# A change to a kernel

A Trainium2 kernel in Tile. Each change is traced through the code before it is run; then its result is given, and at the end why.

## The inputs

From the reference program:

~~~python
D_MODEL = 1024
BATCH = 1
SEQ = 256
DEPTH = 2
N_NSA_HEADS = 8
N_NSA_KV = 2
NSA_GROUP = N_NSA_HEADS // N_NSA_KV
N_SB_HEADS = 4
N_FOX_HEADS = 4
HEAD_DIM = D_MODEL // (N_NSA_HEADS + N_SB_HEADS + N_FOX_HEADS)
MIX_WIDTH = (N_NSA_HEADS + N_SB_HEADS + N_FOX_HEADS) * HEAD_DIM
ROPE_DIM = HEAD_DIM // 4
ROPE_THETA = 500000.0
CMP_BLOCK = 32
CMP_STRIDE = 16
CMP_HIDDEN = HEAD_DIM
SEL_BLOCK = 64
SEL_TOPK = 16
WINDOW = 512
Q_BLOCK = 128
SEL_Q_BLOCK = 32
MEM_LEN = 256
N_MEM_HEADS = 4
MEM_HEAD_DIM = 64
D_FF = 2816
CONV_WIDTH = 3
EPS = 1e-6
NSA_Q = N_NSA_HEADS * HEAD_DIM
NSA_KV = N_NSA_KV * HEAD_DIM
NSA_GATES = 3 * N_NSA_HEADS
SB_W = N_SB_HEADS * HEAD_DIM
FOX_W = N_FOX_HEADS * HEAD_DIM
IN_COLS = NSA_Q + 6 * NSA_KV + NSA_GATES + 3 * SB_W + 3 * FOX_W + N_FOX_HEADS
GRID_W = 64
CTX_LEN = 256
N_MOD = 6
DN_QK_HEADS = 8
DN_V_HEADS = 16
DN_HEAD_DIM = 128
DN_REP = DN_V_HEADS // DN_QK_HEADS
DN_KEY_W = DN_QK_HEADS * DN_HEAD_DIM
DN_CONV = 5
DN_CHUNK = 64
def setup_inputs(seed=0):
    out = dict(first_inputs(seed))
    for name, value in second_inputs(seed + 1).items():
        if name != "x":
            out[name + "_2"] = value
    return out
def setup_inputs(seed=0):
    import zlib
    import numpy as np
    out = dict(_drawn_inputs(seed))
    spreads = {}
    factors = {'norm_mix': 2.997,
     'b_forget': 3.286,
     'cmp_pe_k': 8.0,
     'norm_cross': 8.0,
     'norm_mem': 7.036,
     'conv_b': 4.113,
     'norm1_g_2': 6.154,
     'norm2_g_2': 35.747,
     'final_g_2': 7.392,
     'dn_norm_g_2': 8.0,
     'att_qn_g_2': 8.0,
     'att_kn_g_2': 8.0}
    for name, (base, spread) in spreads.items():
        noise = np.random.default_rng([zlib.crc32(name.encode()), seed]).standard_normal(out[name].shape)
        drawn = base * np.exp(spread * noise) if base else spread * noise
        out[name] = jnp.asarray(drawn.astype(out[name].dtype))
    for name, factor in factors.items():
        out[name] = (out[name] * factor).astype(out[name].dtype)
    return out
~~~

## The kernel

This version passes the check below. Parts that the changes do not touch are left out, as marked.

~~~python
import numpy as np
import concourse.bass as bass
import concourse.bacc as _bacc
import concourse.tile as tile
from concourse import mybir
from concourse._compat import with_exitstack
from concourse.bass_utils import run_bass_kernel_spmd
F32 = mybir.dt.float32
F32R = mybir.dt.float32r
I32 = mybir.dt.int32
U32 = mybir.dt.uint32
AF = mybir.ActivationFunctionType
ALU = mybir.AluOpType
AX = mybir.AxisListType
PSUM = bass.MemoryType.PSUM
DRAM = bass.MemoryType.DRAM
D = 1024
S = 256
# ... lines 19 to 43 left out
def make_consts():
# ... lines 45 to 47 left out
    base, c1, c2, c3 = {}, {}, {}, {}
# ... lines 49 to 55 left out
    for tt in range(2):
# ... lines 57 to 63 left out
    for tt in range(2):
        sl = slice(tt * 128, tt * 128 + 128)
# ... lines 66 to 88 left out
    for tt in range(2):
        sl = slice(tt * 128, tt * 128 + 128)
# ... lines 91 to 93 left out
    for nm, c in (("cst0", base), ("cst1", c1), ("cst2", c2), ("cst3", c3)):
# ... lines 95 to 112 left out
def first_layout(a):
    L = {}
    vp = VecPack()
# ... lines 116 to 124 left out
        for nm in ("k", "v"):
# ... lines 126 to 130 left out
    rows = np.concatenate([np.arange(h * 64, h * 64 + 64) for h in IDX2HEAD] + [np.arange(512, 1024)])
    c2 = [np.arange(512), np.arange(512, 1024)]
    L["w_out"] = np.concatenate([pack(a["w_out"][i][rows], c2) for i in range(2)])
    for nm in ("w_mq", "w_mk"):
# ... lines 135 to 142 left out
        for nm in ("k", "v"):
# ... lines 144 to 153 left out
def second_layout(a):
    L = {}
    vp = VecPack()
# ... lines 157 to 162 left out
    for nm, key in (("dtb", "dn_dt_bias_2"), ("alog", "dn_a_log_2")):
# ... lines 164 to 188 left out
    L["att_kn"] = a["att_kn_g_2"][0]
    L["final_g"] = a["final_g_2"]
    return L, vp.offs
class Env:
    pass
def setup(ctx, tc, aps, voffs):
    E = Env()
    E.nc, E.tc, E.a, E.voffs = tc.nc, tc, aps, voffs
    E.ctx = ctx
    nc = tc.nc
    E.cp = ctx.enter_context(tc.tile_pool(name="const", bufs=1))
    E.wp = E.ps = E.nb = E.wu = None
    E.sp = SPL
    E.cst = {}
    load_const(E, E.cp, "cst0")
    E.ones = E.cp.tile([128, 128], F32, name="ones")
    nc.vector.memset(E.ones, 1.0)
    E.eps = E.cp.tile([128, 1], F32, name="eps")
    nc.vector.memset(E.eps, EPS)
    E.ident = C(E, "ident")
    E.vec = {}
    E.evn = 0
# ... lines 211 to 214 left out
    E.cst[name] = t
def C(E, name):
    k, o, n = COFF[name]
    return E.cst[k][:, o:o + n]
def V(E, pk, name):
    o, n = E.voffs[pk][name]
    return E.vec[pk][:, o:o + n]
def load_vec(E, pool, pk):
    t = pool.tile([128, E.a[pk].shape[1]], F32, name=pk)
    E.nc.scalar.dma_start(t, E.a[pk])
    E.vec[pk] = t
def flat(ap, off, parts, width):
    return bass.AP(tensor=ap.tensor, offset=ap.offset + off, ap=[[width, parts], [1, width]])
def wtile(E, ap, off, kt, width):
    out = []
    per = max(1, E.wu // width)
    tot = kt * width
    k0 = 0
    while k0 < kt:
        n = min(per, kt - k0)
        t = E.wp.tile([128, n * width], F32, name="w", tag="w")
        src = bass.AP(tensor=ap.tensor, offset=ap.offset + off + k0 * width,
                      ap=[[tot, 128], [1, n * width]])
        E.nc.sync.dma_start(t, src)
        out += [t[:, i * width:(i + 1) * width] for i in range(n)]
        k0 += n
    return out
class phase:
    def __init__(self, E, name, wb, side=None, wu=1024, **tags):
        self.wu = wu
        self.E, self.tags, self.name, self.wb, self.side = E, tags, name, wb, side
    def __enter__(self):
        E = self.E
# ... lines 248 to 254 stand in the diff
        if self.tags:
            self.c1.__exit__(*e)
        E.ps, E.wp, E.nb, E.wu = self.old
def bank(E, tag, name):
    return E.ps.tile([128, 512], F32, name=name, tag=tag, bufs=E.nb[tag])
def acc(E, name="acc"):
    return bank(E, "acc", name)
def pst(E, name="ps"):
    return bank(E, "ps", name)
def mm(E, out, lhsT, rhs, start, stop):
    E.nc.tensor.matmul(out, lhsT=lhsT, rhs=rhs, start=start, stop=stop)
def evac(E, out, in_):
    E.evn += 1
    if E.evn % 2:
        E.nc.scalar.copy(out, in_)
    else:
        E.nc.vector.tensor_copy(out, in_)
# ... lines 272 to 284 left out
def rstd(E, pool, x, n, w, name):
    nc = E.nc
    ss = pool.tile([128, n], F32, name=name + "ss", tag="ss")
    for t in range(n):
        sq = pool.tile([128, w], F32, name=name + "sq", tag="sq")
        nc.scalar.activation(sq, x[t], AF.Square, accum_out=ss[:, t:t + 1])
    return rsqrt(E, pool, ss, 1.0 / w, "rs")
def norm_T(E, pool, x, gain, name, shift=None, tag=None, side=None):
    hT = pool.tile([128, 8, 256], F32, name=name, tag=tag or "hT")
    with E.tc.tile_pool(name=name + "n", bufs=1, side=side) as tmp:
        norm_T_(E, tmp, x, gain, name, shift, hT)
    return hT
def norm_T_(E, pool, x, gain, name, shift, hT):
# ... lines 298 to 300 left out
    for t in range(2):
        y = pool.tile([128, D], F32, name=name + "xn", tag="xn", bufs=2)
        nc.vector.tensor_scalar(y, x[t], r[:, t:t + 1], None, op0=ALU.mult)
        xn.append(y)
    for c in range(8):
        if c % 2 == 0:
            p = pst(E)
        o = (c % 2) * 256
        for t in range(2):
            nc.tensor.transpose(p[:, o + t * 128:o + t * 128 + 128], xn[t][:, c * 128:c * 128 + 128], E.ident)
        if shift is None:
# ... lines 312 to 315 left out
        else:
            if c % 2:
                nc.vector.tensor_scalar(hT[:, c], p[:, o:o + 256], gain[:, c:c + 1], shift[:, c:c + 1],
                                        op0=ALU.mult, op1=ALU.add)
            else:
                nc.scalar.activation(hT[:, c], p[:, o:o + 256], AF.Identity, scale=gain[:, c:c + 1],
                                     bias=shift[:, c:c + 1])
def lin_rows(E, hT, w, width, fn):
    kt = len(w)
    p = [acc(E) for _ in range(2)]
    for k in range(kt):
        for tt in range(2):
            mm(E, p[tt][:, :width], hT[:, k, tt * 128:tt * 128 + 128], w[k], k == 0, k == kt - 1)
    for tt in range(2):
        fn(tt, p[tt][:, :width])
def lin_cols(E, hT, ap, off, nt, fn):
    for t in range(nt):
        w = wtile(E, ap, off + t * D * 128, 8, 128)
        o = acc(E)[:, 0:256]
        for k in range(8):
            mm(E, o, w[k], hT[:, k], k == 0, k == 7)
        fn(t, o)
def split(E, P, src, i):
    nc = E.nc
    n = src.shape[-1]
    h = P.tile([128, 512], F32R, name="sh", tag="h")[:, :n]
    l = P.tile([128, 512], F32R, name="sl", tag="l")[:, :n]
    hi, lo = E.sp[i % len(E.sp)]
    if hi:
        nc.vector.tensor_copy(h, src)
    else:
        nc.scalar.copy(h, src)
# ... lines 348 to 357 stand in the diff
            nc.vector.tensor_copy(hi, hT[:, k])
        else:
            nc.scalar.copy(hi, hT[:, k])
        eng = nc.vector if k % 2 else nc.gpsimd
        eng.tensor_tensor(out=lo, in0=hT[:, k], in1=hi.bitcast(F32), op=ALU.subtract)
    return xs
def lin_rows_split(E, P, xs, w, width, fn):
    p = [acc(E) for _ in range(2)]
    for k in range(len(w)):
        h, l = split(E, P, w[k], k)
        for tt in range(2):
            for q, (o, wp) in enumerate(((0, h), (0, l), (256, h))):
                mm(E, p[tt][:, :width], xs[:, k, o + tt * 128:o + tt * 128 + 128], wp[:, :width], k == 0 and q == 0,
                   k == len(w) - 1 and q == 2)
    for tt in range(2):
        fn(tt, p[tt][:, :width])
def lin_cols_split(E, P, xs, ap, off, nt, fn, tag="acc"):
    nc = E.nc
    for t in range(nt):
        p = bank(E, tag, "acs")
        ws = wtile(E, ap, off + t * D * 128, 2, 512)
        for o in (0, 4):
            h, l = split(E, P, ws[o // 4], o // 4)
            for k in range(4):
                c = slice(k * 128, k * 128 + 128)
                mm(E, p, h[:, c], xs[:, o + k], o + k == 0, False)
                mm(E, p[:, 0:256], l[:, c], xs[:, o + k, 0:256], False, o + k == 7)
        s = P.tile([128, 256], F32, name="ssum", tag="s", bufs=2)
        nc.scalar.copy(s, p[:, 256:512])
        nc.vector.tensor_tensor(out=s, in0=p[:, 0:256], in1=s, op=ALU.add)
        fn(t, s)
def softmax_pair(E, pool, logits, causal, rowbias, scale, wts, pv):
# ... lines 390 to 393 left out
    S_ = [pst(E, "S"), pst(E, "S")]
    for tt in range(2):
        for g in range(2):
            o, kl = seg[tt]
            logits(tt, g, S_[g][:, o:o + kl], kl)
    for g in range(2):
        s = S_[g]
        if rowbias is not None:
# ... lines 402 to 404 left out
        if causal:
            d = bass.AP(tensor=s.tensor, offset=s.offset, ap=[list(s.ap[0]), [256, 2], [1, 128]])
            nc.vector.tensor_tensor(out=d, in0=d, in1=C(E, "causal")[:, None, :].to_broadcast([128, 2, 128]),
                                    op=ALU.add)
        m = pool.tile([128, 2], F32, name="mx", tag="mx", bufs=4)
        p = pool.tile([128, 512], F32, name="P", tag="P", bufs=2)
        sm = pool.tile([128, 2], F32, name="sm", tag="sm", bufs=4)
        if not causal:
            nc.vector.tensor_reduce(out=m, in_=s.rearrange("p (t k) -> p t k", t=2), axis=AX.X, op=ALU.max, negate=True)
        for tt in range(2):
# ... lines 415 to 419 left out
        for tt in range(2):
            o, kl = seg[tt]
            nc.scalar.activation(p[:, o:o + kl], s[:, o:o + kl], AF.Exp, bias=m[:, tt:tt + 1], scale=scale,
                                 accum_out=sm[:, tt:tt + 1])
        nc.vector.reciprocal(sm, sm)
        for tt in range(2):
# ... lines 426 to 432 left out
        for src, dst in blocks:
            nc.tensor.transpose(t[:, dst:dst + 128], p[:, src:src + 128], E.ident)
        pt = pool.tile([128, 512], F32, name="PT", tag="PT", bufs=2)
# ... lines 436 to 443 left out
def first_layer(E, i, x, memT_d):
    nc, tc, a = E.nc, E.tc, E.a
    vec = lambda n: V(E, "vec1", n)
    NI = 1024 * 2844
    ctx_pools = []
    with tc.tile_pool(name=f"fl{i}", bufs=1) as P1:
        hT = norm_T(E, P1, x, vec(f"norm_mix{i}"), "hmix")
        ch = [len(c) for c in in_chunks()]
        offs = np.concatenate([[0], np.cumsum(ch)]) * 1024 + i * NI
        oT = P1.tile([128, 8, 256], F32, name="oT")
# ... lines 454 to 456 left out
        gs = P1.tile([128, 2, 24], F32, name="gs")
        PQc = tc.tile_pool(name=f"fq{i}", bufs=1)
        PQ = PQc.__enter__()
# ... lines 460 to 476 left out
        for kv in range(2):
# ... lines 478 to 485 left out
        for tt in range(2):
# ... lines 487 to 517 left out
        kb = PQ.tile([128, 2, 16, 30], F32, name="kb")
        hid_ps = acc(E, "hid")
        for kv, nm in enumerate("kv"):
            pe = vec(f"pe_{nm}{i}")
            for g in range(2):
                src = kd[:, 2 * kv + g]
# ... lines 524 to 543 left out
        P2, WK = P2c.__enter__(), WKc.__enter__()
        ptc = P2.tile([120, 256], F32, name="ptc")
        pT = pst(E)
        for tt in range(2):
# ... lines 548 to 550 left out
            s = WK.tile([128, 8, 15], F32, name="cs")
# ... lines 552 to 566 left out
        for j in range(4):
            o = acc(E, "o")[:, :256]
            mm(E, o, vbd[:, 2 * j:2 * j + 2].rearrange("p h d -> p (h d)"), ptc, True, False)
            for br in range(2):
                kt = qkT[:, 4 + br]
                def logits(tt, g, out, kl):
                    mm(E, out, qkT[g * 64:g * 64 + 64, j, tt * 128:tt * 128 + 128],
                       kt[g * 64:g * 64 + 64, 0:kl], True, True)
# ... lines 575 to 589 left out
        for tt in range(2):
# ... lines 591 to 605 left out
        for tt in range(2):
            nc.tensor.transpose(p2[:4, tt * 128:tt * 128 + 128], cc[:, tt], E.ident)
        nc.vector.tensor_copy(cT, p2[:4, 0:256])
        for pr in range(2):
            o = acc(E, "o")[:, :256]
            Z, L, AT = [], [], []
            for g in range(2):
# ... lines 613 to 623 left out
                nm = C(E, "nstrictT")
# ... lines 625 to 641 left out
        for pr in range(2):
            o = acc(E, "o")[:, :256]
            def logits(tt, g, out, kl):
                hh = 2 * pr + g
                mm(E, out, sT[g * 64:g * 64 + 64, 4 + pr, tt * 128:tt * 128 + 128],
                   sT[g * 64:g * 64 + 64, 6 + pr, 0:kl], True, False)
                mm(E, out, C(E, "nsel")[:4, hh * 128:hh * 128 + 128], cT[:, 0:kl], False, True)
# ... lines 649 to 656 left out
        for n in range(2):
            w = wtile(E, a["w_out"], i * D * D + n * D * 512, 8, 512)
            def fo(tt, p):
# ... lines 660 to 662 left out
    with tc.tile_pool(name=f"fc{i}", bufs=1) as P1, tc.tile_pool(name=f"fcw{i}", bufs=2) as WK:
# ... lines 664 to 672 left out
        hT = norm_T(E, P1, x, vec(f"norm_cross{i}"), "hcr")
        qT = P1.tile([128, 2, 256], F32, name="qT")
        lin_cols(E, hT, a["w_mq"], i * D * 256, 2, lambda t, p: evac(E, qT[:, t], p))
        oT = P1.tile([128, 2, 256], F32, name="oTc")
        for pr in range(2):
            o = acc(E, "o")[:, :256]
            def logits(tt, g, out, kl):
                mm(E, out, qT[g * 64:g * 64 + 64, pr, tt * 128:tt * 128 + 128], kmT[g * 64:g * 64 + 64, pr], True, True)
# ... lines 681 to 692 left out
    with tc.tile_pool(name=f"ff{i}", bufs=1) as P1, tc.tile_pool(name=f"ffw{i}", bufs=3) as WK, \
            tc.tile_pool(name=f"ffs{i}", bufs=FB) as PU:
        hT = norm_T(E, P1, x, vec(f"norm_ffn{i}"), "hff")
# ... lines 696 to 743 left out
def bcast_row(E, pool, ap, n, name):
    t = pool.tile([128, n], F32, name=name)
    E.nc.scalar.dma_start(t, bass.AP(tensor=ap.tensor, offset=ap.offset, ap=[[0, 128], [1, n]]))
    return t
# ... lines 748 to 752 left out
def load_rows(E, pool, ap, name):
    x = []
    for t in range(2):
        xt = pool.tile([128, D], F32, name=f"{name}{t}")
        E.nc.scalar.dma_start(xt, ap[t * 128:t * 128 + 128])
        x.append(xt)
    return x
def first_block(E, pool, dram):
    nc, tc, a = E.nc, E.tc, E.a
    x = load_rows(E, pool, a["x"], "x")
    with tc.tile_pool(name="fb", bufs=1) as PB:
# ... lines 764 to 766 left out
        with tc.tile_pool(name="mem", bufs=1) as PM:
# ... lines 768 to 786 left out
        with tc.tile_pool(name="ffn", bufs=1) as PF:
# ... lines 788 to 790 left out
def ada(E, i, t=None, chunks=range(12), side=None):
# ... lines 792 to 795 left out
    with E.tc.tile_pool(name=f"ada{i}{chunks[0]}", bufs=1, side=side) as P:
# ... lines 797 to 810 left out
def ada_gain(E, t, par, st, g, name):
    nc = E.nc
    o = E.cp.tile([128, 8], F32, name=name)
    nc.vector.scalar_tensor_tensor(out=o, in0=t[:, (par + 1) * 8:(par + 2) * 8, st], scalar=1.0, in1=g,
                                   op0=ALU.add, op1=ALU.mult)
    sh = E.cp.tile([128, 8], F32, name=name + "s")
    nc.vector.tensor_copy(sh, t[:, par * 8:par * 8 + 8, st])
    return o, sh
def ada_row(E, pool, t, par, st, name):
    row = pool.tile([128, D], F32, name=name)
    for h in range(2):
        p = pst(E)
        for c in range(4):
            col = t[:, par * 8 + h * 4 + c, st:st + 1]
            mm(E, p[:, c * 128:c * 128 + 128], col.to_broadcast([128, 128]), E.ident, True, True)
        evac(E, row[:, h * 512:h * 512 + 512], p)
    return row
CH_TILE = (0, 1, 1, 0)
POS = (0, 2, 3, 1)
def dn_gates(E, P1, hT, side=None):
    nc, tc, a = E.nc, E.tc, E.a
    vec = lambda n: V(E, "vec2", n)
    G_ = Env()
    for n in ("beta", "nbeta", "bdec", "neG", "eGs", "g", "G"):
        setattr(G_, n, P1.tile([128, 4, 16], F32, name=n))
    G_.egl = P1.tile([128, 4, 2, 16], F32, name="egl")
    beta, g, G = G_.beta, G_.g, G_.G
    with tc.tile_pool(name="dng", bufs=1, side=side) as PA:
# ... lines 839 to 894 left out
        self.E, self.name, self.side, self.tags = E, name, side, tags
    def __enter__(self):
        E = self.E
        self.old = E.ps, E.nb
        self.c = E.tc.tile_pool(name=self.name, bufs=1, space=PSUM, side=self.side)
        E.ps, E.nb = self.c.__enter__(), self.tags
    def __exit__(self, *e):
        self.c.__exit__(*e)
        self.E.ps, self.E.nb = self.old
def deltanet(E, x, A, B, gate, St_d, fresh, nm, side=None):
    nc, tc = E.nc, E.tc
    with tc.tile_pool(name=nm + "p", bufs=1, side=side) as P1:
        load_const(E, P1, "cst2")
        hT = norm_T(E, P1, x, A, "hdn", shift=B, side=side)
        with tc.tile_pool(name=nm + "s", bufs=1, side=side) as PS, tc.tile_pool(name=nm + "w", bufs=2, side=side) as WK, \
# ... lines 910 to 912 left out
def dn_groups(E, P1, x, gate, St_d, fresh, hT, PG, PS, WK, PD, side):
    nc, tc, a = E.nc, E.tc, E.a
    vec = lambda n: V(E, "vec2", n)
# ... lines 916 to 918 left out
        krow = PG.tile([128, 2, 4, 128], F32, name="krow")
# ... lines 920 to 958 left out
                    rows = krow[:, ti] if kind else WK.tile([128, 4, 128], F32, name="qrow", bufs=1)
# ... lines 960 to 993 left out
    def mats(gi, kq, qkT, N):
# ... lines 995 to 1030 left out
        R = PS.tile([128, 32, 32], F32, name="R", tag="t4", bufs=3)
# ... lines 1032 to 1076 left out
    def scan(gi, kq, krow, vrow, qkT, Rc):
# ... lines 1078 to 1082 left out
        for s in range(4):
            ti, sg = CH_TILE[s], s // 2
            zero = fresh and s == 0
            last = s == 3 and not fresh
            for qh in range(4):
# ... lines 1088 to 1090 left out
                X = vrow[:, ti, hs]
                if not zero:
                    kqb = bank(E, "kq", "kq")
                    X = WK.tile([128, 2, 128], F32, name="X")
# ... lines 1095 to 1159 left out
    def output(gi, ob, sz):
        for tt in range(2):
            for hg in range(2):
                o = ob[:, tt, hg * 4:hg * 4 + 4]
                r = rstd(E, WK, [o[:, e] for e in range(4)], 4, 128, "on")
                pt = pst(E)
# ... lines 1166 to 1169 left out
                for j, c in enumerate(((3, 0), (2, 1))[tt]):
                    sl = (slice(None), slice(hg * 4, hg * 4 + 4), slice(c * 64, c * 64 + 64))
                    nc.vector.scalar_tensor_tensor(out=sz[sl], in0=pv[:, :, j * 64:j * 64 + 64], scalar=vec("dng"),
                                                   in1=sz[sl], op0=ALU.mult, op1=ALU.mult)
        for n in range(2):
            w = wtile(E, a["dn_w_out"], (n * 2 + gi) * D * 512, 8, 512)
            def fo(tt, p):
                y = WK.tile([128, 512], F32, name="yo", bufs=1)
                nc.vector.tensor_tensor(out=y, in0=p, in1=g1[:, n * 512:n * 512 + 512], op=ALU.mult)
                sl = x[tt][:, n * 512:n * 512 + 512]
                nc.gpsimd.tensor_tensor(out=sl, in0=sl, in1=y, op=ALU.add)
            lin_rows(E, sz, w, 512, fo)
    G_ = dn_gates(E, P1, hT, side)
# ... lines 1183 to 1191 left out
    g1 = gate()
# ... lines 1193 to 1197 left out
def peer_route(E, P, WK, i, lin, order=(0, 1)):
# ... lines 1199 to 1208 left out
        for tt in order:
# ... lines 1210 to 1224 left out
    for tt in order:
# ... lines 1226 to 1229 left out
        for h in range(8):
# ... lines 1231 to 1233 left out
            c1 = cand[:, h]
            nc.vector.max(out=best[:, h, 0:8], in_=c1)
            nc.vector.max_index(out=pos[:, h, 0:8], in_max=best[:, h, 0:8], in_values=c1)
            c2 = WK.tile([128, 256], F32, name="c2")
# ... lines 1238 to 1241 left out
        for c in range(2):
# ... lines 1243 to 1258 left out
            nc.vector.tensor_reduce(out=r.rearrange("p h a -> p (h a)"), in_=cand.rearrange("p h (a b) -> p (h a) b", a=16),
                                    axis=AX.X, op=ALU.add)
# ... lines 1261 to 1268 left out
        sm = WK.tile([128, 8], F32, name="gsm")
# ... lines 1270 to 1273 left out
def peer_prep(E, P, i, x, A, B, h_d, rt, nm, side=None):
    nc, tc = E.nc, E.tc
    hT = norm_T(E, P, x, A, "hp", shift=B, side=side)
# ... lines 1277 to 1284 left out
    with tc.tile_pool(name=nm + "w", bufs=2, side=side) as WK:
        for t, (idx, gate, _) in enumerate(peer_route(E, P, WK, i, lambda *z: lin_cols(E, hT, *z))):
            nc.gpsimd.tensor_copy(rt[t][0], idx)
            nc.gpsimd.tensor_copy(rt[t][1], gate.rearrange("p h a -> p (h a)"))
def gather_dot(E, P, R, ix, gt, h_d, c):
# ... lines 1290 to 1292 left out
    for k in range(128):
# ... lines 1294 to 1296 left out
        nc.vector.scalar_tensor_tensor(out=g, in0=g, scalar=1.0, in1=h, op0=ALU.mult, op1=ALU.mult,
                                       accum_out=c[:, k:k + 1])
# ... lines 1299 to 1312 left out
class Dense:
    def __init__(self, E, P, i, xs):
        self.E, self.i, self.xs = E, i, xs
        self.sl = P.tile([128, 3, 256], F32, name="sl")
        self.iota = P.tile([128, 128], F32, name="iota")
        E.nc.gpsimd.iota(self.iota, pattern=[[1, 128]], base=0, channel_multiplier=0,
                         allow_small_or_imprecise_dtypes=True)
    def prep(self, P, PU, nm):
        E, nc, tc = self.E, self.E.nc, self.E.tc
        with tc.tile_pool(name=nm + "w", bufs=2) as WK:
            fl = lambda t: t.rearrange("p h a -> p (h a)")
            lin = lambda *z: lin_cols_split(E, PU, self.xs, *z, tag="y")
            for t, (idx, gate, idf) in enumerate(peer_route(E, P, WK, self.i, lin)):
                p = pst(E)
                for j, src in enumerate((idf[0], idf[1], gate)):
                    nc.tensor.transpose(p[:, j * 128:j * 128 + 128], fl(src), E.ident)
                nc.scalar.copy(self.sl[:, :, t * 128:t * 128 + 128], p[:, 0:384].rearrange("p (j t) -> p j t", j=3))
    def g(self, c):
        return self.G[c // 64][:, c % 64]
    def up(self, c, PU, n):
        E, nc, a = self.E, self.E.nc, self.E.a
        p = bank(E, "y", "au")
        for o in (0, 4):
            ut = E.wp.tile([128, 512], F32, name="ut", tag="w")
            nc.sync.dma_start(ut, a["peer_ut"][self.i, c, :, o:o + 4].rearrange("p k e -> p (k e)"))
            h, l = split(E, PU, ut, o // 4)
            for k in range(4):
                e = slice(k * 128, k * 128 + 128)
                mm(E, p, h[:, e], self.xs[:, o + k], o + k == 0, False)
                mm(E, p[:, 0:256], l[:, e], self.xs[:, o + k, 0:256], False, o + k == 7)
        g = self.g(c)
        cf = PU.tile([128, 256], F32, name="cf", tag="cf", bufs=2)
        nc.scalar.copy(cf, p[:, 256:512])
# ... lines 1346 to 1351 left out
    def spread(self, WK, t, n):
        E, nc = self.E, self.E.nc
        L = WK.tile([128, 4, 128], F32, name="ohl", bufs=OB)
        R = WK.tile([128, 4, 128], F32, name="ohr", bufs=OB)
        col = lambda j: self.sl[:, j, t:t + 4, None].to_broadcast([128, 4, 128])
        for j in range(4):
            nc.scalar.activation(L[:, j], self.iota, AF.Abs, bias=self.sl[:, 1, t + j:t + j + 1], scale=-1.0)
        nc.scalar.activation(L, L, AF.Relu, scale=-1.0, bias=1.0)
        nc.vector.tensor_tensor(out=R, in0=self.iota[:, None, :].to_broadcast([128, 4, 128]), in1=col(0),
                                op=ALU.is_equal)
        nc.gpsimd.tensor_tensor(out=R, in0=R, in1=col(2), op=ALU.mult)
        p = bank(E, "gp", "gp")
# ... lines 1364 to 1366 left out
        for h in range(2):
# ... lines 1368 to 1370 left out
            if m:
                nc.vector.tensor_tensor(out=g[:, :, 0:m], in0=ph[:, :, 0:m], in1=g[:, :, 0:m], op=ALU.mult)
            if m < 64:
                nc.scalar.copy(g[:, :, m:64], ph[:, :, m:64])
    def up_spread(self, PU, WK):
        for c in range(N0):
            self.up(c, PU, 0)
        c = N0
        for t in range(0, 256, 4):
            self.spread(WK, t, c)
            if t % (4 * GR) == 4 * GR - 4:
                self.up(c, PU, t + 4)
# ... lines 1383 to 1392 stand in the diff
            nc.vector.tensor_tensor(out=gs[:, 1], in0=g, in1=gs[:, 0].bitcast(F32), op=ALU.subtract)
            r = self.i * 16384 + c * 128
            for n in range(2):
                vt = E.wp.tile([128, 512], F32, name="vt", tag="w")
                nc.sync.dma_start(vt, a["peer_v"][r:r + 128, n * 512:n * 512 + 512])
                h, l = split(E, PV, vt, n)
# ... lines 1399 to 1405 stand in the diff
            for n in range(2):
                cs = slice(n * 512, n * 512 + 512)
                o = WK.tile([128, 512], F32, name="yo", tag="h")
                nc.vector.tensor_tensor(out=o, in0=self.y[t][n], in1=g2[:, cs], op=ALU.mult)
                nc.vector.tensor_tensor(out=x[t][:, cs], in0=x[t][:, cs], in1=o, op=ALU.add)
def peer_in(E, x, A, B, nm):
    Pc = E.tc.tile_pool(name=nm + "s", bufs=1, side="right")
    P = Pc.__enter__()
# ... lines 1414 to 1420 stand in the diff
        PUc = tc.tile_pool(name=nm + "u", bufs=HB, side="right")
        PU = PUc.__enter__()
        M = Dense(E, PW, i, xs)
        with tc.tile_pool(name=nm + "G", bufs=1) as PG:
            M.G = [PG.tile([128, 64, 256], F32, name="G0")]
            with tc.tile_pool(name=nm + "r", bufs=1) as P:
                sp, E.sp = E.sp, SPQ
                M.prep(P, PU, nm)
                E.sp = sp
            if bg is not None:
                z = PW.tile([128, 1], F32, name="z")
                nc.vector.tensor_scalar(z, M.sl[:, 0, 255:256], 0.0, 0.0, op0=ALU.is_ge, op1=ALU.mult)
            with tc.tile_pool(name=nm + "H", bufs=1) as PH:
                M.G.append(PH.tile([128, 64, 256], F32, name="G1"))
                with tc.tile_pool(name=nm + "k", bufs=2) as WK:
                    M.up_spread(PU, WK)
# ... lines 1437 to 1448 stand in the diff
FB = 4
SPL, SPF = ((0, 0), (1, 1)), ((0, 0), (0, 1))
# ... lines 1451 to 1523 stand in the diff
                t = pst(E)
# ... lines 1525 to 1542 stand in the diff
    nc.gpsimd.memset(E.cs, 0.0)
    nc.scalar.activation(E.cs[:, :, 0], V(E, "vec2", "c"), AF.Silu)
    nc.scalar.activation(E.cs[:, :, 1], V(E, "vec2", "cc"), AF.Silu)
@with_exitstack
def build(ctx, tc, aps, out, voffs):
    E = setup(ctx, tc, aps, voffs)
    nc, a = E.nc, aps
    vec = lambda n: V(E, "vec2", n)
    load_vec(E, E.cp, "vec2")
    second_cond(E)
    dram = ctx.enter_context(tc.tile_pool(name="spill", bufs=1, space=DRAM))
    St_d = dram.tile([128, 4096], F32, name="St_d")
    xc_d, hc_d, yc_d, x_d = (dram.tile([256, D], F32, name=n) for n in ("xc_d", "hc_d", "yc_d", "x_d"))
# ... lines 1556 to 1559 left out
    DNB = dict(acc=2, ps=3, kq=1, tx=1, su=1)
    with tc.tile_pool(name="ctxp", bufs=1, side="right") as PC, phase(E, "pc", 4, side="right", **DNB), \
            tc.tile_pool(name="stc", bufs=1, side="right") as PS:
        xc = load_rows(E, PC, a["ctx"], "xc")
        m0 = ada(E, 0, None, range(4), side="right")
        A, B = ada_gain(E, m0, 0, 1, vec("n10"), "a1c")
        def gate():
            ada(E, 0, m0, range(4, 12), side="right")
            return ada_row(E, PS, m0, 2, 1, "g1c")
        deltanet(E, xc, A, B, gate, St_d, True, "dc", side="right")
        store(xc_d, xc)
    PBc = tc.tile_pool(name="bg", bufs=1, side="right")
    PB = PBc.__enter__()
    rt = [(PB.tile([128, 128], I32, name=f"ix{t}"), PB.tile([128, 128], F32, name=f"gt{t}")) for t in range(2)]
    with phase(E, "pq", 4, side="right", acc=1, ps=1), tc.tile_pool(name="cp", bufs=1, side="right") as P:
        A, B = ada_gain(E, m0, 3, 1, vec("n20"), "a2c")
        peer_prep(E, P, 0, load_rows(E, P, xc_d, "xcl"), A, B, hc_d, rt, "pc", side="right")
    with tc.tile_pool(name="xres", bufs=1) as PX:
        E.sp = SPF
        with phase(E, "pf", 8, acc=2, ps=4):
            x = first_block(E, PX, dram)
        E.sp = SPL
        with tc.tile_pool(name="ga", bufs=GA, side="right") as R:
            c = [PB.tile([128, 128], F32, name=f"co{t}") for t in range(2)]
            gather_dot(E, PB, R, *rt[0], hc_d[0:128], c[0])
            gather_sum(E, PB, R, rt[0][0], c[0], yc_d[0:128])
            gather_dot(E, PB, R, *rt[1], hc_d[128:256], c[1])
            nc.sync.dma_start(ix_d, rt[1][0])
            nc.sync.dma_start(co_d, c[1])
        PBc.__exit__(None, None, None)
        A, B = ada_gain(E, m0, 0, 0, vec("n10"), "a1l")
        with phase(E, "pl", 4, **DNB), tc.tile_pool(name="stl", bufs=1) as PS:
            m1 = []
            def gate():
                m1.append(ada(E, 1))
                return ada_row(E, PS, m0, 2, 0, "g1l")
            deltanet(E, x, A, B, gate, St_d, False, "dl")
        m1 = m1[0]
        A, B = ada_gain(E, m0, 3, 0, vec("n20"), "a2l0")
        pi = peer_in(E, x, A, B, "p0")
        store(x_d, x)
    def bg(R, z):
        ix, c = R.tile([128, 128], I32, name="ixl", bufs=1), R.tile([128, 128], F32, name="col", bufs=1)
        nc.sync.dma_start(ix, ix_d)
        nc.sync.dma_start(c, co_d)
# ... lines 1605 to 1631 stand in the diff
        gf = bcast_row(E, P, a["final_g"], D, "gf")
        final_norm(E, P, x, gf, "fin")
        for t in range(2):
            nc.sync.dma_start(out[t * 128:t * 128 + 128], x[t])
def kernel(**inputs):
    a = {k: np.asarray(v) for k, v in inputs.items()}
    L, vo = {}, {}
    l1, vo["vec1"] = first_layout(a)
    l2, vo["vec2"] = second_layout(a)
    L.update(l1)
    L.update(l2)
    L.update(CONSTS)
    nc = _bacc.Bacc("TRN2", target_bir_lowering=False, num_devices=1)
# ... lines 1645 to 1650 left out
    out = nc.dram_tensor("out_0_dram", (S, D), F32, kind="ExternalOutput").ap()
# ... lines 1652 to 1654 left out
    return r.results[0]["out_0_dram"].reshape(1, S, D)
~~~

## The check

Each version is built for the chip and then run in the instruction-level simulator with its race detector on. The run must end, and the outputs must be finite and agree with the reference within bounds. A version can fail by a data race, a semaphore race, a deadlock, NaN or inf, wrong values, a read of memory that it has not written, or a refusal by the build. The simulator fills memory that was never written with NaN and refuses most reads of bytes that still belong to an earlier tile. Tile gives a tile its slot at its first write; tiles of one tag take their slots in the order in which the code first writes them, while other ready work may be reordered; a deadlock over slots is found when the kernel is built. The race detector takes semaphore waits and drains, with what follows from them, as order. Queue order serves between TensorE's matmuls and transposes, except in the row-tile case below; on another engine it does not order a compute instruction's write after an earlier compute instruction's read, whatever the distance. It also counts as data races, when nothing orders them, two engines on one PSUM bank and 32-partition quadrant, reads included; two matmuls from different row tiles of one tiling mode into one bank and quadrant; and two Pool instructions in which different Q7 cores both read or both write the same 16 partitions, the cores being counted from each operand's start partition. A wait on an engine's compute instruction covers its earlier compute instructions. Most reads of SBUF or PSUM bytes last written under another tensor's name are refused, padding included.

## Change 1, to the kernel above

~~~diff
--- before.py
+++ after.py
@@ -248,7 +248,9 @@
         self.old = (E.ps, E.wp, E.nb, E.wu)
         self.c1 = E.tc.tile_pool(name=self.name + "ps", bufs=1, space=PSUM, side=self.side)
         self.c2 = E.tc.tile_pool(name=self.name + "wt", bufs=self.wb, side=self.side)
-        E.ps, E.wp, E.nb, E.wu = (self.c1.__enter__() if self.tags else None), self.c2.__enter__(), self.tags, self.wu
+        E.wp, E.wu = self.c2.__enter__(), self.wu
+        if self.tags:
+            E.ps, E.nb = self.c1.__enter__(), self.tags
     def __exit__(self, *e):
         E = self.E
         self.c2.__exit__(*e)
@@ -348,10 +350,11 @@
     eng = nc.vector if lo else nc.gpsimd
     eng.tensor_tensor(out=l, in0=src, in1=h.bitcast(F32), op=ALU.subtract)
     return h, l
-def split_x(E, P, hT, name):
+def split_x(E, P, hT, name, xs=None):
     nc = E.nc
     n = hT.shape[1]
-    xs = P.tile([128, n, 512], F32R, name=name)
+    if xs is None:
+        xs = P.tile([128, n, 512], F32R, name=name)
     for k in range(n):
         hi, lo = xs[:, k, 0:256], xs[:, k, 256:512]
         if k % 2:
@@ -1383,10 +1386,12 @@
                 c += 1
         for c in range(c, 128):
             self.up(c, PU, 256)
-    def down(self, PV):
+    def down(self, PV, cs, first, last):
         E, nc, a = self.E, self.E.nc, self.E.a
-        self.y = y = [[bank(E, "y", "y") for _ in range(2)] for _ in range(2)]
-        for c in range(128):
+        if first == cs[0]:
+            self.y = [[bank(E, "y", "y") for _ in range(2)] for _ in range(2)]
+        y = self.y
+        for c in cs:
             g = self.g(c)
             gs = PV.tile([128, 2, 256], F32R, name="gs", bufs=4)
             nc.scalar.copy(gs[:, 0], g)
@@ -1399,7 +1404,7 @@
                 for t in range(2):
                     for gp, vp in ((0, h), (0, l), (1, h)):
                         mm(E, y[t][n], gs[:, gp, t * 128:t * 128 + 128], vp,
-                           c == 0 and gp == 0 and vp is h, c == 127 and gp == 1)
+                           c == first and gp == 0 and vp is h, c == last and gp == 1)
     def finish(self, WK, x, g2):
         nc = self.E.nc
         for t in range(2):
@@ -1414,7 +1419,7 @@
     with phase(E, nm + "q", 1, ps=4), E.tc.tile_pool(name=nm + "l", bufs=1) as PL:
         xs = split_x(E, P, norm_T(E, PL, x, A, "hp", shift=B), "xs")
     return Pc, xs
-def lat_peer(E, i, Pc, xs, g2f, nm, out, bg=None):
+def lat_peer(E, i, Pc, xs, g2f, nm, out, bg=None, mid=None):
     nc, tc = E.nc, E.tc
     with phase(E, nm, UB, wu=512, **DPS), tc.tile_pool(name=nm + "x", bufs=1) as PW, \
             tc.tile_pool(name=nm + "b", bufs=GB) as PB:
@@ -1437,12 +1442,17 @@
                 PUc.__exit__(None, None, None)
                 Pc.__exit__(None, None, None)
                 x = out()
-                with tc.tile_pool(name=nm + "v", bufs=VB, side="right") as PV, \
-                        tc.tile_pool(name=nm + "e", bufs=1, side="right") as PE:
-                    M.down(PV)
-                    M.finish(PV, x, g2f(PE))
-        if bg is not None:
-            bg(PB, z)
+                PVc = tc.tile_pool(name=nm + "v", bufs=VB, side="right")
+                PV = PVc.__enter__()
+                M.down(PV, range(64, 128), 64, 63)
+                if bg is not None:
+                    bg(PB, z)
+            if mid is not None:
+                mid()
+            with tc.tile_pool(name=nm + "e", bufs=1) as PE:
+                M.down(PV, range(64), 64, 63)
+                M.finish(PV, x, g2f(PE))
+            PVc.__exit__(None, None, None)
     return x
 SPQ = ((0, 0), (0, 0))
 SPLIT_FFN = (True, True)
@@ -1451,73 +1461,125 @@
 UB, HB, VB, OB, N0, GR, GB = 5, 5, 5, 2, 56, 1, 2
 GA = 6
 DPS = dict(acc=1, ps=1, gp=2, y=4)
-def head_norm_rope(E, WK, src, nh, g, tt, rope, dst):
+def rope_gain(E, P, tt, g, name):
     nc = E.nc
-    sq = WK.tile([128, nh, 128], F32, name="hsq")
-    ss = WK.tile([128, nh], F32, name="hss")
-    nc.vector.tensor_tensor(out=sq, in0=src, in1=src, op=ALU.mult)
-    nc.vector.tensor_reduce(out=ss, in_=sq, axis=AX.X, op=ALU.add)
+    c = P.tile([128, 128], F32, name=f"{name}c{tt}")
+    s = P.tile([128, 128], F32, name=f"{name}s{tt}")
+    nc.gpsimd.tensor_tensor(out=c, in0=C(E, f"ac{tt}"), in1=g, op=ALU.mult)
+    two = lambda t: t.rearrange("p (d two) -> p d two", two=2)
+    for o in range(2):
+        nc.gpsimd.tensor_tensor(out=two(s)[:, :, o], in0=two(C(E, f"as{tt}"))[:, :, o], in1=two(g)[:, :, 1 - o],
+                                op=ALU.mult)
+    return c, s
+def head_norm(E, WK, src, nh, dst):
+    nc = E.nc
+    ss = WK.tile([128, 2, nh], F32, name="hss")
+    rows = []
+    for tt in range(2):
+        r = WK.tile([128, nh, 128], F32, name="hrw", bufs=2)
+        nc.scalar.copy(r.rearrange("p h d -> p (h d)"), src[tt])
+        for h in range(nh):
+            q = WK.tile([128, 128], F32, name="hsq")
+            nc.scalar.activation(q, r[:, h], AF.Square, accum_out=ss[:, tt, h:h + 1])
+        rows.append(r)
     ss = rsqrt(E, WK, ss, 1.0 / 128, "hn")
+    for tt in range(2):
+        dst(tt, rows[tt], ss[:, tt])
+def head_rope(E, WK, rows, r, nh, gcs):
+    nc = E.nc
+    gc, gs = gcs
+    y = WK.tile([128, nh, 128], F32, name="hry")
+    sw = WK.tile([128, nh, 128], F32, name="hsw")
+    nc.vector.tensor_tensor(out=y, in0=rows, in1=gc[:, None, :].to_broadcast([128, nh, 128]), op=ALU.mult)
+    s4 = lambda t: t.rearrange("p h (d two) -> p h d two", two=2)
+    sn = gs.rearrange("p (d two) -> p d two", two=2)
+    for o in range(2):
+        nc.gpsimd.tensor_tensor(out=s4(sw)[:, :, :, o], in0=s4(rows)[:, :, :, 1 - o],
+                                in1=sn[:, None, :, o].to_broadcast([128, nh, 64]), op=ALU.mult)
+    nc.vector.tensor_tensor(out=y, in0=y, in1=sw, op=ALU.add)
+    nc.vector.tensor_tensor(out=y, in0=y, in1=r[:, :, None].to_broadcast([128, nh, 128]), op=ALU.mult)
+    return y
+def heads_T(E, y, nh, dst):
+    pt = pst(E)
     for h in range(nh):
-        nc.vector.scalar_tensor_tensor(out=sq[:, h], in0=src[:, h], scalar=ss[:, h:h + 1], in1=g,
-                                       op0=ALU.mult, op1=ALU.mult)
-    if not rope:
-        nc.gpsimd.tensor_copy(dst, sq)
-        return
-    b3 = lambda n: C(E, n)[:, None, :].to_broadcast([128, nh, 128])
-    nc.vector.tensor_tensor(out=dst, in0=sq, in1=b3(f"ac{tt}"), op=ALU.mult)
-    sw = WK.tile([128, nh, 128], F32, name="hsw")
-    s4 = lambda t: t.rearrange("p h (d two) -> p h d two", two=2)
-    sn = C(E, f"as{tt}").rearrange("p (d two) -> p d two", two=2)
-    for o in range(2):
-        nc.gpsimd.tensor_tensor(out=s4(sw)[:, :, :, o], in0=s4(sq)[:, :, :, 1 - o],
-                                in1=sn[:, None, :, o].to_broadcast([128, nh, 64]), op=ALU.mult)
-    nc.vector.tensor_tensor(out=dst, in0=dst, in1=sw, op=ALU.add)
-def att_kv(E, P, WK, hT, kT, v, kb0, kn, rope):
-    nc = E.nc
-    w = wtile(E, E.a["att_w_in"], 2 * D * 512, 8, 512)
-    def f(tt, p):
-        k = WK.tile([128, 2, 128], F32, name="krow")
-        evac(E, v[:, kb0 + tt], p[:, 256:512])
-        kr = WK.tile([128, 2, 128], F32, name="kraw")
-        nc.scalar.copy(kr.rearrange("p h d -> p (h d)"), p[:, 0:256])
-        head_norm_rope(E, WK, kr, 2, kn, tt, rope, k)
-        pt = pst(E)
-        for g in range(2):
-            nc.tensor.transpose(pt[:, g * 128:g * 128 + 128], k[:, g], E.ident)
-        evac(E, kT[:, :, (kb0 + tt) * 128:(kb0 + tt) * 128 + 128], pt[:, 0:256].rearrange("p (g t) -> p g t", g=2))
-    lin_rows(E, hT, w, 512, f)
-def attention(E, xl, Al, Bl, hcT, g1, kT, v, kn, qn):
+        E.nc.tensor.transpose(pt[:, h * 128:h * 128 + 128], y[:, h], E.ident)
+    evac(E, dst, pt[:, :nh * 128].rearrange("p (h t) -> p h t", h=nh))
+def ctx_keys(E, PK, g2, A, B, xc_d, yc_d, kn):
+    nc, tc = E.nc, E.tc
+    kT = PK.tile([128, 2, 256], F32, name="kTc")
+    v = PK.tile([128, 2, 256], F32, name="vc")
+    with tc.tile_pool(name="ck", bufs=1) as P1, phase(E, "ckp", 4):
+        with tc.tile_pool(name="cx", bufs=1) as PX:
+            xc = load_rows(E, PX, xc_d, "xcr")
+            yc = load_rows(E, PX, yc_d, "ycr")
+            g2 = g2(PX)
+            for t in range(2):
+                nc.gpsimd.tensor_tensor(out=yc[t], in0=yc[t], in1=g2, op=ALU.mult)
+                nc.gpsimd.tensor_tensor(out=xc[t], in0=xc[t], in1=yc[t], op=ALU.add)
+            hT = norm_T(E, P1, xc, A, "hc", shift=B)
+        w = wtile(E, E.a["att_w_in"], 2 * D * 512, 8, 512)
+        p = [bank(E, "gp", "kv") for _ in range(2)]
+        for k in range(8):
+            for tt in range(2):
+                mm(E, p[tt], hT[:, k, tt * 128:tt * 128 + 128], w[k], k == 0, k == 7)
+        for tt in range(2):
+            evac(E, v[:, tt], p[tt][:, 256:512])
+        def dst(tt, rows, r):
+            for h in range(2):
+                nc.vector.scalar_tensor_tensor(out=rows[:, h], in0=rows[:, h], scalar=r[:, h:h + 1], in1=kn,
+                                               op0=ALU.mult, op1=ALU.mult)
+            heads_T(E, rows, 2, kT[:, :, tt * 128:tt * 128 + 128])
+        head_norm(E, P1, [q[:, 0:256] for q in p], 2, dst)
+    return kT, v
+def attention(E, xl, A, B, g1, kc, vc):
     nc, tc, a = E.nc, E.tc, E.a
-    with tc.tile_pool(name="atp", bufs=1) as P, tc.tile_pool(name="atw", bufs=2) as WK:
-        hT = norm_T(E, P, xl, Al, "hat", shift=Bl)
-        att_kv(E, P, WK, hT, kT, v, 2, kn, True)
+    with tc.tile_pool(name="atp", bufs=1) as P, tc.tile_pool(name="atw", bufs=2) as WK, \
+            tc.tile_pool(name="ats", bufs=4) as PU:
+        xs = P.tile([128, 8, 512], F32R, name="xs")
+        kT = P.tile([128, 2, 256], F32, name="kTl")
+        v = P.tile([128, 2, 256], F32, name="vl")
         qT = P.tile([128, 8, 256], F32, name="qT")
+        with tc.tile_pool(name="ath", bufs=1) as PH:
+            hT = norm_T(E, PH, xl, A, "hat", shift=B)
+            split_x(E, P, hT, "xs", xs)
+        def rows(n, nh, gcs, dst):
+            w = wtile(E, a["att_w_in"], n * D * 512, 8, 512)
+            p = []
+            lin_rows_split(E, PU, xs, w, 512, lambda tt, q: p.append(q))
+            if n == 2:
+                for tt in range(2):
+                    evac(E, v[:, tt], p[tt][:, 256:512])
+            head_norm(E, WK, [q[:, 0:nh * 128] for q in p], nh,
+                      lambda tt, x, r: heads_T(E, head_rope(E, WK, x, r, nh, gcs[tt]), nh,
+                                               dst[:, :, tt * 128:tt * 128 + 128]))
+        rows(2, 2, E.kg, kT)
         for n in range(2):
-            w = wtile(E, a["att_w_in"], n * D * 512, 8, 512)
-            def f(tt, p):
-                qr = WK.tile([128, 4, 128], F32, name="qraw")
-                evac(E, qr.rearrange("p h d -> p (h d)"), p)
-                q = WK.tile([128, 4, 128], F32, name="qrow")
-                head_norm_rope(E, WK, qr, 4, qn, tt, True, q)
-                pt = pst(E)
-                for h in range(4):
-                    nc.tensor.transpose(pt[:, h * 128:h * 128 + 128], q[:, h], E.ident)
-                evac(E, qT[:, n * 4:n * 4 + 4, tt * 128:tt * 128 + 128], pt.rearrange("p (h t) -> p h t", h=4))
-            lin_rows(E, hT, w, 512, f)
-        oT = P.tile([128, 8, 256], F32, name="oT")
+            rows(n, 4, E.qg, qT[:, n * 4:n * 4 + 4])
+        os = P.tile([128, 8, 512], F32R, name="xs")
         sc = 128.0 ** -0.5
+        def logits(h):
+            S_ = []
+            for tt in range(2):
+                s = bank(E, "S", "S")
+                q = qT[:, h, tt * 128:tt * 128 + 128]
+                mm(E, s[:, 0:256], q, kc[:, h // 4], True, True)
+                mm(E, s[:, 256:512], q, kT[:, h // 4], True, True)
+                S_.append(s)
+            return S_
+        nxt = logits(0)
         for h in range(8):
             g = h // 4
+            S_ = nxt
+            if h < 7:
+                nxt = logits(h + 1)
             pt = WK.tile([128, 4, 256], F32, name="apt")
             for tt in range(2):
-                s = acc(E, "S")
-                mm(E, s, qT[:, h, tt * 128:tt * 128 + 128], kT[:, g], True, True)
-                m = WK.tile([128, 1], F32, name="am")
+                s = S_[tt]
+                m = WK.tile([128, 1], F32, name="am", bufs=4)
                 nc.vector.tensor_reduce(out=m, in_=s, axis=AX.X, op=ALU.max, negate=True)
                 nc.vector.tensor_scalar(m, m, sc, None, op0=ALU.mult)
-                p = WK.tile([128, 512], F32, name="ap")
-                sm = WK.tile([128, 1], F32, name="asm")
+                p = WK.tile([128, 512], F32, name="ap", bufs=4)
+                sm = WK.tile([128, 1], F32, name="asm", bufs=4)
                 nc.scalar.activation(p, s, AF.Exp, bias=m, scale=sc, accum_out=sm)
                 nc.vector.reciprocal(sm, sm)
                 nc.vector.tensor_scalar(p, p, sm, None, op0=ALU.mult)
@@ -1525,18 +1587,19 @@
                 for kb in range(4):
                     nc.tensor.transpose(t[:, kb * 128:kb * 128 + 128], p[:, kb * 128:kb * 128 + 128], E.ident)
                 evac(E, pt[:, :, tt * 128:tt * 128 + 128], t.rearrange("p (k q) -> p k q", k=4))
-            o = acc(E, "o")
+            o = acc(E, "o")[:, 0:256]
             for kb in range(4):
-                mm(E, o[:, 0:256], v[:, kb, g * 128:g * 128 + 128], pt[:, kb], kb == 0, kb == 3)
-            evac(E, oT[:, h], o[:, 0:256])
+                mm(E, o, (vc, v)[kb // 2][:, kb % 2, g * 128:g * 128 + 128], pt[:, kb], kb == 0, kb == 3)
+            nc.scalar.copy(os[:, h, 0:256], o)
+            nc.vector.tensor_tensor(out=os[:, h, 256:512], in0=o, in1=os[:, h, 0:256].bitcast(F32), op=ALU.subtract)
         for n in range(2):
             w = wtile(E, a["att_w_out"], n * D * 512, 8, 512)
             def fo(tt, p):
                 y = WK.tile([128, 512], F32, name="yo")
                 sl = xl[tt][:, n * 512:n * 512 + 512]
                 nc.vector.tensor_tensor(out=y, in0=p, in1=g1[:, n * 512:n * 512 + 512], op=ALU.mult)
-                nc.gpsimd.tensor_tensor(out=sl, in0=sl, in1=y, op=ALU.add)
-            lin_rows(E, oT, w, 512, fo)
+                nc.vector.tensor_tensor(out=sl, in0=sl, in1=y, op=ALU.add)
+            lin_rows_split(E, PU, os, w, 512, fo)
 def second_cond(E):
     nc = E.nc
     E.cs = E.cp.tile([128, 8, 32], F32, name="cs")
@@ -1605,27 +1668,27 @@
         ixz = R.tile([128, 128], I32, name="ixz", bufs=1)
         nc.vector.tensor_scalar(ixz, ix, z, None, op0=ALU.add)
         gather_sum(E, R, R, ixz, c, yc_d[128:256])
-    x = lat_peer(E, 0, *pi, lambda P: ada_row(E, P, m0, 5, 0, "g2l"), "p0",
-                 lambda: load_rows(E, ctx.enter_context(tc.tile_pool(name="xlast", bufs=1, side="right")), x_d, "x1"), bg)
-    with tc.tile_pool(name="attk", bufs=1) as PA, phase(E, "pz", 8, acc=4, ps=4):
+    A, B = ada_gain(E, m1, 0, 1, vec("n11"), "a1c1")
+    Al, Bl = ada_gain(E, m1, 0, 0, vec("n11"), "a1l1")
+    x, att = [], []
+    def rows():
+        x.extend(load_rows(E, ctx.enter_context(tc.tile_pool(name="xlast", bufs=1, side="right")), x_d, "x1"))
+        att.append(tc.tile_pool(name="attk", bufs=1, side="right"))
+        att.append(att[0].__enter__())
+        return x
+    def keys():
+        with tc.tile_pool(name="ckn", bufs=1) as P:
+            att.extend(ctx_keys(E, att[1], lambda P: ada_row(E, P, m0, 5, 1, "g2c"), A, B, xc_d, yc_d,
+                                bcast_row(E, P, a["att_kn"], 128, "kn")))
+    lat_peer(E, 0, *pi, lambda P: ada_row(E, P, m0, 5, 0, "g2l"), "p0", rows, bg, keys)
+    with tc.tile_pool(name="attg", bufs=1) as PA, phase(E, "pz", 8, S=4, acc=2, ps=2):
         load_const(E, PA, "cst3")
-        kT = PA.tile([128, 2, 512], F32, name="kT")
-        v = PA.tile([128, 4, 256], F32, name="v")
-        kn = bcast_row(E, PA, a["att_kn"], 128, "kn")
-        qn = bcast_row(E, PA, a["att_qn"], 128, "qn")
-        A, B = ada_gain(E, m1, 0, 1, vec("n11"), "a1c1")
-        with tc.tile_pool(name="ck", bufs=1, side="right") as P1, tc.tile_pool(name="ckw", bufs=1, side="right") as WK:
-            xc = load_rows(E, P1, xc_d, "xcr")
-            yc = load_rows(E, P1, yc_d, "ycr")
-            g2 = ada_row(E, P1, m0, 5, 1, "g2c")
-            for t in range(2):
-                nc.gpsimd.tensor_tensor(out=yc[t], in0=yc[t], in1=g2, op=ALU.mult)
-                nc.gpsimd.tensor_tensor(out=xc[t], in0=xc[t], in1=yc[t], op=ALU.add)
-            hc = norm_T(E, P1, xc, A, "hc", shift=B, side="right")
-            att_kv(E, P1, WK, hc, kT, v, 0, kn, False)
-        A, B = ada_gain(E, m1, 0, 0, vec("n11"), "a1l1")
+        for n in ("q", "k"):
+            g = bcast_row(E, PA, a[f"att_{n}n"], 128, n + "n")
+            setattr(E, n + "g", [rope_gain(E, PA, tt, g, n) for tt in range(2)])
         g1 = ada_row(E, PA, m1, 2, 0, "g1l1")
-        attention(E, x, A, B, None, g1, kT, v, kn, qn)
+        attention(E, x, Al, Bl, g1, *att[2:])
+    att[0].__exit__(None, None, None)
     A, B = ada_gain(E, m1, 3, 0, vec("n21"), "a2l1")
     lat_peer(E, 1, *peer_in(E, x, A, B, "p1"), lambda P: ada_row(E, P, m1, 5, 0, "g2l"), "p1", lambda: x)
     with tc.tile_pool(name="fin", bufs=1) as P:
~~~

### Trace

1. The hunks in order.
- `phase.__enter__`: enters the weight pool first and replaces `E.ps`/`E.nb` only when tags exist.
- `split_x`: accepts a ready tile.
- `down`: takes a chunk range with `first` and `last`; four PSUM banks of tag `y` live across calls.
- `lat_peer`: two `down` calls, `bg` between them, a new `mid`, pools `v` (right) and `e` (left).
- `rope_gain`, `head_norm`, `head_rope`, `heads_T` replace `head_norm_rope`; `ctx_keys` replaces the context half of `att_kv`.
- `attention`: split products, tag `S`, tile `os` under the name `xs`, separate keys `kc`/`kT` and values `vc`/`v`.
- `build`: early `ada_gain` calls, pool `attk` opened in `rows`, tags `S=4, acc=2, ps=2`.

2. `phase`. `ctx_keys` opens `phase(E, "ckp", 4)` with no tags, so `E.ps` stays `lat_peer`'s pool and `E.nb` stays `acc=1, ps=1, gp=2, y=4`. On exit, `c1` is left alone and `self.old` is restored. The `pst` and `bank(E, "gp", "kv")` calls find their tags.

3. `down`. First call: `cs = range(64, 128)`, `first == cs[0]`, so four `y` banks are made. At c=64 only `gp == 0 and vp is h` starts; the next two products add. c=96 and c=127 neither start nor stop. Second call: `cs[0]` is 0, so `self.y` is kept; c=0 adds, and c=63 with `gp == 1` stops. Chunks 0 to 127 each occur once.

Could something between the calls clear the bits? The Trainium skill's PSUM page says a `first_mm` matmul clears its own bank only. `keys` uses banks of `ps` and `gp`, and the `y` tiles remain live until `finish`. Closed.

4. `self.g(c)` for c of 64 and above reads `M.G[1]`, in pool `H`; the first `down` call stands inside that pool's scope. The second reads G0, still open. Pools reusing H's bytes wait for the release of G1.

5. Pool nesting. On the right: `PUc` and `Pc` close, `rows` opens `xlast` then `attk`, then `PVc` opens. `PVc` closes before `attk`, which closes after `attention`, before `peer_in` opens another right pool. On the left: `ckn`, `ck`, `ckpwt`, `cx` nest, `cx` closing first; `e` opens after H. Every order is last-in, first-out. For layer 1 `mid` and `bg` are None and `out` returns `x`.

6. Space. During the first `down`, `attk` adds 4 KiB while `e` (4 KiB) is gone from that point. During `keys`, the H region of 64 KiB is free: weights 16, rows 16, `g2` 4, `hT` 8, norm temporaries about 12, head tiles about 3, `kn` 0.5, hence about 60 KiB. In `attention`: weights 32, `P` 28, norm pieces 20, `WK` about 33, `PU` 16, `PA` roughly 11 and right-side pools 12, hence about 152 KiB plus constants; the total cannot be formed, but the margin looks wide.

7. `ctx_keys`. Who writes `yc_d[128:256]`? `gather_sum` in `bg`, issued in code before `mid()`; `yc_d` is a DRAM tile, so the read is a tracked dependency. `xc_d` was stored long before. The eight weight pieces come as four tiles of 1024 columns in four slots. Each of the two `gp` banks receives 8 matmuls, start at k=0, stop at 7. With `ps=1`, `norm_T`, `ada_row` and `heads_T` each fill one bank and evacuate it before the next first write, so no circular wait arises.

8. `head_norm`. `hrw` has `bufs=2`; both rows live until `dst` uses them, and the next call's rows come later in code. `ss` of shape [128, 2, nh] is written column by column by `accum_out`, all 2·nh columns, before `rsqrt`. The body of `rsqrt` is left out, so whether it accepts three dimensions cannot be read; nothing printed shows a refusal. Tiles of unequal nh under one tag use the maximum size.

9. Rope algebra. Formerly the output was `x·r·g·ac` plus the swapped `x·r·g` times `as`. Now `s[o] = as[o]·g[1-o]` and `sw[o] = rows[1-o]·s[o]`, and the sum is multiplied by `r`. The gain index follows the source element, so values agree. `load_const(E, PA, "cst3")` precedes `rope_gain`, as it preceded the former use of `ac`/`as`. The GpSimd operands are all SBUF with full partitions; `sw` is written for o=0 and o=1 before the add.

10. `lin_rows_split` in `rows`. It takes two `acc` banks; `p` keeps them until the scalar copies in `head_norm`, and the next call's banks follow. `xs` and the split weights are both F32R. V is evacuated from columns 256:512 only for n=2, where keys are 0:256, matching the old layout.

11. `os` shares the one slot of tag `xs`. Does its first write collide with readers? The last reads of `xs` are the matmuls of `rows(1, ...)`, earlier in code than `nc.scalar.copy(os[:, h, 0:256], o)` and independent of `os`; the slot is released, then written. No cycle. Both halves of all 8 heads are written before the output product. The subtraction has one PSUM input and one SBUF input, legal for VectorE.

12. `logits` lookahead. h=0 takes S banks 0 and 1, h=1 takes 2 and 3 before h=0 is processed. At h=1, `logits(2)` needs h=0's banks, whose reductions and exponentials stand earlier and need only those banks. At h=7 none is made. Two complete groups share one bank: the second start clears bits, not the first half's data. Both matmuls are full-row, same column tile, in queue order.

13. Key order. Score columns 0:256 come from `kc`, 256:512 from `kT`; kb 0 and 1 use `vc`, 2 and 3 use `v`, both with `g * 128`. This matches the old joint layout. `att[2:]` is exactly `[kc, vc]`.

14. `finish` and PSUM. `g2f(PE)` uses `ps`, still entered. Its output tag `h` belongs to PV, whose earlier tiles are released by the down matmuls. In `attention`'s `fo`, SBUF accumulation into `xl` moved from Pool to VectorE, with both operands in SBUF at partition 0.

15. Weighing. No certain fault was met. The riskiest access is G1's region reused by `keys` while `y` stays open, closed by `M.down(PV, range(64, 128), 64, 63)` ending before H closes. The residual doubts are the unseen `rsqrt` shape handling and the unformed space totals. The forecast is a pass.

Verdict before the run: it passes the check (chance of passing: 80 in 100).

### Result

The version passed the check.

## Why change 1 passed

A near version deadlocked:

~~~text
DeadlockException: Deadlock detected!
Tile hrw_27372 (needed by I-27373, InstTensorCopy from kernel.py::1480) is waiting for a slot of tag 'hrw' (without tag= or offset=, a tile's tag is its name) of pool 'ck' (bufs=1); all of that tag's slots are held by hrw_27366.
Tile sh_29347 (needed by I-29349, InstTensorCopy from kernel.py::349) is waiting for a slot of tag 'h' of pool 'ats' (bufs=4); all of that tag's slots are held by sh_29307, sh_29317, sh_29327, sh_29337.
[cut]
~~~

From that version to this one:

~~~diff
--- before.py
+++ after.py
@@ -1477,5 +1477,5 @@
     rows = []
     for tt in range(2):
-        r = WK.tile([128, nh, 128], F32, name="hrw")
+        r = WK.tile([128, nh, 128], F32, name="hrw", bufs=2)
         nc.scalar.copy(r.rearrange("p h d -> p (h d)"), src[tt])
         for h in range(nh):
~~~

The place most easily broken is `head_norm`. Its first loop allocates one row tile for each `tt` and keeps both with `rows.append(r)`; only the second loop hands them to `dst`. So two `hrw` tiles are live together. `ctx_keys` passes `P1` as `WK`, and that pool is `tc.tile_pool(name="ck", bufs=1)`. The line that keeps it right is `r = WK.tile([128, nh, 128], F32, name="hrw", bufs=2)`, which overrides the pool's count.

Without `bufs=2`, the tile for `tt=1` needs a slot at `nc.scalar.copy(...)`. The only slot is held by the `tt=0` tile, whose last readers stand in `dst`, and these need `rsqrt` of the whole `ss`, whose `tt=1` columns are computed from the `tt=1` tile that this copy writes. The message names exactly this: tag `hrw`, pool `ck` (bufs=1), held by `hrw_27366`. The rule comes from the code and the message: tiles of one tag alive at once must not outnumber its slots.

In `attention` the pool `atw` has `bufs=2`, so the count there is the same with or without the override. The message's second entry, tag `h` of pool `ats`, is likely a consequence: work queued behind the first wait. The cut message does not show that link. The build finds this deadlock, so no program reaches a chip.

The trace in hindsight. Step 8 decided it: `hrw` has `bufs=2` and both rows live until `dst` uses them. It did not note that `ck` has `bufs=1`, which makes the override essential, and step 15 named the G1 region as riskiest instead.

Step 10 holds at "`p` keeps them until the scalar copies in `head_norm`": for n=2 the V columns are also read from `p` by `evac(E, v[:, tt], p[tt][:, 256:512])`, and one of two such calls goes to VectorE, but both stand before those copies in the code.

Step 8 left the three-dimensional `rsqrt` argument open, since its body is not printed; the pass settles that the build accepts it and the values agree. Step 6's unformed space totals are settled too: the build found room.

To carry over. When a loop is split so that tiles made in a first pass are consumed in a second, count the tiles alive together against the slots of every pool the helper is given, here `ck` with one and `atw` with two.
